# A change to a kernel

A Trainium2 kernel in raw Bass. Each change is traced through the code before it is run; then its result is given, and at the end why.

## The inputs

From the reference program:

~~~python
D_MODEL = 2048
BATCH = 1
SEQ = 256
DEPTH = 2
HEAD_DIM = 128
GRID_W = 64
Q_BLOCK = 128
ROPE_THETA = 10000.0
EPS = 1e-6
A_HEADS = 4
A_KV_HEADS = 2
B_HEADS = 4
B_NOPE = 128
B_ROPE = 64
B_V = HEAD_DIM
B_Q_RANK = 384
B_KV_RANK = 256
C_HEADS = 4
C_KV_HEADS = 2
WINDOW = 128
D_HEADS = 4
D_HALF = HEAD_DIM // 2
N_BUCKETS = 32
MAX_DISTANCE = 128
N_BIAS_HEADS = C_HEADS + D_HEADS
D_FF = 4 * D_MODEL
N_MOD = 6
SPLIT_SIZES = (A_HEADS * HEAD_DIM, A_KV_HEADS * HEAD_DIM, A_KV_HEADS * HEAD_DIM,
               B_Q_RANK, B_KV_RANK, B_ROPE,
               C_HEADS * HEAD_DIM, C_KV_HEADS * HEAD_DIM, C_KV_HEADS * HEAD_DIM,
               D_HEADS * HEAD_DIM, D_HEADS * HEAD_DIM, D_HEADS * HEAD_DIM)
IN_COLS = sum(SPLIT_SIZES)
SPLIT_POINTS = tuple(int(v) for v in np.cumsum(SPLIT_SIZES)[:-1])
MIX_WIDTH = (A_HEADS + B_HEADS + C_HEADS + D_HEADS) * HEAD_DIM
kernel_name = 'hybrid_parallel_head_group_encoder'
_drawn_inputs = setup_inputs
def setup_inputs(seed: int = 0) -> dict:
    key = jax.random.key(seed)
    ks = jax.random.split(key, 21)
    def nrm(k, shape, scale):
        return jax.random.normal(k, shape, jnp.float32) * scale
    def gain(k, shape):
        return 1.0 + 0.02 * jax.random.normal(k, shape, jnp.float32)
    return {
        'x': nrm(ks[0], (BATCH, SEQ, D_MODEL), 1.0),
        'c': nrm(ks[1], (BATCH, D_MODEL), 1.0),
        'w_ada': nrm(ks[2], (DEPTH, D_MODEL, N_MOD * D_MODEL), 0.5 * D_MODEL ** -0.5),
        'b_ada': nrm(ks[3], (DEPTH, N_MOD * D_MODEL), 0.02),
        'norm1': gain(ks[4], (DEPTH, D_MODEL)),
        'w_in': nrm(ks[5], (DEPTH, D_MODEL, IN_COLS), D_MODEL ** -0.5),
        'a_q_norm': gain(ks[6], (DEPTH, HEAD_DIM)),
        'a_k_norm': gain(ks[7], (DEPTH, HEAD_DIM)),
        'b_q_norm': gain(ks[8], (DEPTH, B_Q_RANK)),
        'b_kv_norm': gain(ks[9], (DEPTH, B_KV_RANK)),
        'b_w_uq': nrm(ks[10], (DEPTH, B_Q_RANK, B_HEADS * (B_NOPE + B_ROPE)), B_Q_RANK ** -0.5),
        'b_w_ukv': nrm(ks[11], (DEPTH, B_KV_RANK, B_HEADS * (B_NOPE + B_V)), B_KV_RANK ** -0.5),
        'c_sink': nrm(ks[12], (DEPTH, C_HEADS), 1.0),
        'd_lambda': nrm(ks[13], (DEPTH, 4, D_HALF), 0.1),
        'd_sub_norm': gain(ks[14], (DEPTH, HEAD_DIM)),
        'w_out': nrm(ks[15], (DEPTH, MIX_WIDTH, D_MODEL), MIX_WIDTH ** -0.5),
        'norm2': gain(ks[16], (DEPTH, D_MODEL)),
        'w_ff1': nrm(ks[17], (DEPTH, D_MODEL, D_FF), D_MODEL ** -0.5),
        'w_ff2': nrm(ks[18], (DEPTH, D_FF, D_MODEL), D_FF ** -0.5),
        'rel_bias': nrm(ks[19], (N_BUCKETS, N_BIAS_HEADS), 0.5),
        'final_norm': gain(ks[20], (D_MODEL,)),
    }
def setup_inputs(seed=0):
    import zlib
    import numpy as np
    out = dict(_drawn_inputs(seed))
    spreads = {}
    factors = {'norm1': 8.0,
     'a_q_norm': 8.0,
     'a_k_norm': 8.0,
     'b_q_norm': 8.0,
     'b_kv_norm': 8.0,
     'b_w_uq': 2.945,
     'c_sink': 8.0,
     'd_lambda': 8.0,
     'd_sub_norm': 8.0,
     'norm2': 4.598,
     'final_norm': 2.866}
    for name, (base, spread) in spreads.items():
        noise = np.random.default_rng([zlib.crc32(name.encode()), seed]).standard_normal(out[name].shape)
        drawn = base * np.exp(spread * noise) if base else spread * noise
        out[name] = __import__('jax').numpy.asarray(drawn.astype(out[name].dtype))
    for name, factor in factors.items():
        out[name] = (out[name] * factor).astype(out[name].dtype)
    return out
~~~

## The kernel

This version passes the check below. Parts that the changes do not touch are left out, as marked.

~~~python
import math
from contextlib import ExitStack
import concourse.bass as bass
from concourse import mybir
F32 = mybir.dt.float32
F32R = mybir.dt.float32r
ALU = mybir.AluOpType
ACT = mybir.ActivationFunctionType
AX_X = mybir.AxisListType.X
P = 128
SEQ = 256
TOK = SEQ // P
D = 2048
KT = D // P
DEPTH = 2
N_MOD = 6
HD = 128
EPS = 1e-6
COLS = 512
STEPS = KT // 2
# ... lines 21 to 24 left out
GROUPS = 4
GROUP_BLOCKS = 8
GSTEPS = GROUP_BLOCKS * STEPS
R0, R1 = 0, 1
W_IN_BLOCKS = [(1024, 512, R0, 0), (1536, 192, R0, 512),
               (2752, 512, R1, 0), (3264, 512, R1, 512), (3776, 512, R1, 1024),
               (0, 512, R0, 0), (512, 512, R0, 512),
               (1728, 512, R1, 0), (2240, 512, R1, 512)]
N_IN = len(W_IN_BLOCKS)
N_OUT = D // COLS
MIX_STEPS = (N_IN + N_OUT) * STEPS
LAYER_TILES = MIX_STEPS + GROUPS * GSTEPS
W_OUT_ROWS = [4, 6, 12, 14, 0, 2, 8, 10]
B_QR, B_KVR, B_NOPE, B_ROPE = 384, 256, 128, 64
HEADS = [(g, i) for g in "BDAC" for i in range(4)]
ROW_TILE = {"A": 0, "B": 4, "C": 8, "D": 12}
SCALE = {"A": HD ** -0.5, "B": (B_NOPE + B_ROPE) ** -0.5, "C": HD ** -0.5, "D": (HD // 2) ** -0.5}
LAM_INIT = [0.8 - 0.6 * math.exp(-0.3 * l) for l in range(DEPTH)]
MASKED = -3.0e38
ADA_LAYER = N_MOD * D // COLS
ADA_FIRST = 2 * D // COLS
ADA_MIX = [(8, 12), (36, 8)]
ADA_MLP = [(20, 4), (44, 1)]
# ... lines 48 to 59 stand in the diff
    return sums
def ada_stores(at, lag):
    return {q + lag: b for q, b in ada_sums(at).items()}
def ada_loads(at, lead):
    loads = {}
    for tile in range(len(at) // 2):
        loads.setdefault(max(0, at[2 * tile] - lead), []).append(tile)
    return loads
C_IDENT, C_FLIP, C_ACOS, C_ASIN, C_SCOS, C_SSIN, C_END = 0, 128, 256, 512, 768, 896, 1024
# ... lines 69 to 81 stand in the diff
        jobs[STEPS * (b + 1)].append(("evac_in", b))
    jobs[17] += [("b_squares", 0), ("b_rstd", 0)]
    jobs[18] += [("b_scale", 0)]
    jobs[19] += [("b_t", 0)]
    for u in range(7):
# ... lines 87 to 100 stand in the diff
            if g == "D" and stage == "out":
# ... lines 102 to 114 stand in the diff
        staged = sorted((x for x in jobs[s] if x[0] in LAGS), key=lambda x: x[1])
        order[s] = [x for x in fixed if x[0] != "gate_row"] + staged + \
                   [x for x in fixed if x[0] == "gate_row"]
    return order
JOBS = make_jobs()
S0, S1, TB, OB = range(4)
UP_BANK = [S0, S1, TB, S0, S1, TB, S0]
QK_BANK = [S0, S1, TB, S0]
def banks_of(kind, arg):
# ... lines 124 to 129 left out
    if kind == "qk_t":
        return [QK_BANK[arg[1]]]
    if kind == "scores":
        return [S0, S1] if HEADS[arg][0] == "D" else [arg % 2]
    if kind in ("probs_t", "d_t", "gate_row"):
        return [TB]
    if kind in ("pv", "ada_columns"):
        return [OB]
    return []
SETUP_USES = {S0: 2, S1: 2, TB: 1, OB: 0}
FLIP_BANKS = [S0, S1, TB, S0, S1, TB, S0, S1]
class Uses:
    def __init__(self):
        self.at = {}
        n = {S0: 0, S1: 0, TB: 0, OB: 0}
        def use(key, banks):
            self.at[key] = [(b, n[b]) for b in banks]
            for b in banks:
                n[b] += 1
        use(("setup", "t"), [S0])
        use(("setup", "par"), [S1])
        use(("setup", "bias0"), [TB])
        use(("setup", "bias1"), [S1])
        for h in range(8):
            use(("setup", "flip", h), [FLIP_BANKS[h]])
        for a in range(ADA_FIRST):
            use(("ada", a), [OB])
        for l in range(DEPTH):
            for u in range(8):
# ... lines 159 to 168 stand in the diff
            for b in (S0, S1):
                n[b] += GROUPS * 4
            first, count = ADA_MLP[l]
            for b in range(GROUPS * count):
                use(("ada", first + b), [OB])
            for j in range(4):
                use(("gate2_row", l, j), [TB])
USES = Uses().at
def build(nc, a):
    ctx = ExitStack()
    with ctx:
# ... lines 180 to 183 left out
        x = sb("x", [P, TOK, D])
# ... lines 185 to 187 left out
        mid_lo = sb("mid_lo", [P, KT, SEQ], F32R)
        w_raw = sb("w_raw", [P, W_SLOTS, 2, COLS])
        w_hi = sb("w_hi", [P, S_SLOTS, 2, COLS], F32R)
        w_lo = sb("w_lo", [P, S_SLOTS, 2, COLS], F32R)
        stage = sb("stage", [P, ADA_MIX_SLOTS * 2 * COLS + 11 * SEQ])
        ada_raw = stage[:, 0:ADA_SLOTS * 2 * COLS].rearrange("p (s t n) -> p s t n", s=ADA_SLOTS, t=2)
        qk = stage[:, ADA_MIX_SLOTS * 2 * COLS:].rearrange("p (h n) -> p h n", h=11)
        proj = sb("proj", [P, 5120])
        bias = sb("bias", [P, 8, 384])
        b_up_w = sb("b_up_w", [P, 3 * 768 + 2 * 1024])
        ada_acc = sb("ada_acc", [P, 2, COLS])
        probs_all = sb("probs_all", [P, 3 * COLS])
        rope_buf = sb("rope_buf", [P, 2, 768])
        consts = sb("consts", [P, C_END])
        mods = sb("mods", [P, DEPTH, N_MOD * KT])
        par_t = sb("par_t", [P, Q_END + DEPTH * N_MOD * KT])
        gains = sb("gains", [P, DEPTH, 2, HD])
        sink = sb("sink", [P, DEPTH * 4])
        cs = sb("cs", [P, KT])
        stats = sb("stats", [P, ST_END])
# ... lines 208 to 215 left out
        region = [proj[:, 0:2048].rearrange("p (t n) -> p t n", t=TOK),
                  proj[:, 2048:5120].rearrange("p (t n) -> p t n", t=TOK)]
        gate_row = proj[:, 0:D]
        hidden = proj[:, 2048:4096].rearrange("p (q t n) -> p q t n", q=2, t=TOK)
        added = proj[:, 4096:5120].rearrange("p (t n) -> p t n", t=TOK)
# ... lines 221 to 229 left out
        probs_t = probs_all[:, 2 * COLS:].rearrange("p (t n) -> p t n", t=TOK)
# ... lines 231 to 256 left out
        w_used = sem("w_used")
        act_evac = sem("act_evac")
# ... lines 259 to 276 left out
        a_squares = sem("a_squares")
        a_ready = sem("a_ready")
# ... lines 279 to 285 left out
        head_lo = sem("head_lo")
# ... lines 287 to 296 left out
        def evac_of(l, i):
            if i < N_IN:
                return act_evac, ACT_EVACS * l + 2 * (i + 1)
            if i < N_IN + N_OUT:
                return dve_evac, DVE_EVACS * l + 2 * (i - N_IN + 1)
            return ff_evac_of(l, 0, i - N_IN - N_OUT)
# ... lines 303 to 312 left out
        def value_of(h):
            g, i = HEADS[h]
            if g == "B":
                return b_v[:, :, HD * i:HD * (i + 1)]
            if g == "D":
                return region[R1][:, :, 1024 + HD * i:1024 + HD * (i + 1)]
            first = {"A": 768, "C": 768}[g] + HD * (i // 2)
            return region[R0 if g == "A" else R1][:, :, first:first + HD]
        def ada_use(blk):
            return USES["ada", blk][0][1]
        def ada_slot(where, tile):
            return tile % ADA_PHASES[where][2]
        ADA_PHASES = {}
        landed = [0] * ADA_SLOTS
        for where, first, count, slots in [("setup", 0, ADA_FIRST, ADA_SLOTS)] + [
                phase for l in range(DEPTH) for phase in (
                    (f"mix{l}", *ADA_MIX[l], ADA_MIX_SLOTS),
                    (f"mlp{l}", ADA_MLP[l][0], GROUPS * ADA_MLP[l][1], ADA_SLOTS))]:
            ADA_PHASES[where] = (first, list(landed), slots)
            for slot in range(slots):
                landed[slot] += 16 * count * STEPS // slots
        def ada_landed_count(where, blk, tile):
            first, before, slots = ADA_PHASES[where]
            per = 16 * STEPS // slots
            return blk * per + (before[tile % slots] - first * per + 16 * (tile // slots + 1))
        def last_ada_before(k):
            return ada_use([7, 19, 31, 43][k]) + 1
        block = ctx.enter_context(nc.Block())
        @block.sync
        def _(sp):
            def load_w(l, n, source, width=COLS, slot=None):
                total = LAYER_TILES * l + n
                if not (isinstance(total, int) and total < W_SLOTS):
                    sp.wait_ge(w_hi_ready, total - W_SLOTS + 1)
                    sp.wait_ge(w_lo_ready, total - W_SLOTS + 1)
                sp.dma_start(w_raw[:, slot, :, 0:width], source).then_inc(w_landed[slot], 16)
            def mix_tile(l, n):
                b, s = divmod(n, STEPS)
                if b < N_IN:
                    c0, width = W_IN_BLOCKS[b][0:2]
                    w = a["w_in"][l].rearrange("(t p) n -> p t n", p=P)
# ... lines 354 to 360 stand in the diff
                n = MIX_STEPS + g * GSTEPS + q
                if i < 4:
                    w = a["w_ff1"][l].rearrange("(t p) n -> p t n", p=P)
                    source = w[:, 2 * s:2 * s + 2, bass.ds(g * (4 * COLS) + i * COLS, COLS)]
                else:
                    w = a["w_ff2"][l].rearrange("(t p) n -> p t n", p=P)
                    source = w[:, bass.ds(g * KT + 2 * s, 2), COLS * (i - 4):COLS * (i - 3)]
                load_w(l, n, source, COLS, q % W_SLOTS)
            def load_ada(where, blk, j, l, tile):
                slot = ada_slot(where, tile)
                first, _, slots = ADA_PHASES[where]
                if isinstance(blk, int) and blk and blk == first and tile < ADA_MIX_SLOTS:
                    slots = ADA_MIX_SLOTS
                if not (isinstance(blk, int) and blk == 0 and tile < slots):
                    sp.wait_ge(ada_acc_done, blk * (2 * STEPS) + 2 * (tile - slots + 1))
                w = a["w_ada"][l].rearrange("(p t) n -> p t n", t=KT)
                sp.dma_start(ada_raw[:, slot], w[:, 2 * tile:2 * tile + 2, bass.ds(j * COLS, COLS)]
                             ).then_inc(ada_landed[slot], 16)
            sp.dma_start(cs[:, :], a["c"][0].rearrange("(p t) -> p t", t=KT)).then_inc(c_landed, 16)
            for b in range(ADA_FIRST):
                for s in range(STEPS):
# ... lines 382 to 387 left out
            def mlp_group(l, g, last):
                first, count = ADA_MLP[l]
                loads = ada_loads(ADA_MLP_AT[l], 1)
                for q in range(GSTEPS):
                    for tile in loads.get(q, ()):
                        i, s = divmod(tile, STEPS)
                        blk = g * count + (first + i)
                        al = 0 if isinstance(blk, int) and blk < ADA_LAYER else 1
                        if isinstance(blk, int) and blk == ADA_MLP[l][0] and s == ADA_MIX_SLOTS:
                            for b, k in USES[l, "scores", 15]:
                                sp.wait_ge(full[b], k + 1)
                        load_ada(f"mlp{l}", blk, g * count + (first + i - ADA_LAYER * al), al, s)
                    if q + W_SLOTS < GSTEPS:
                        ff_tile(l, g, q + W_SLOTS)
                    elif not last:
# ... lines 403 to 431 left out
            for t in range(TOK):
                sp.wait_ge(x_new, 16 * DEPTH + t + 1)
# ... lines 434 to 436 left out
        def _(act):
            chain = [0]
            def link(ins):
                chain[0] += 1
                ins.then_inc(act_prev, 1)
                act.wait_ge(act_prev, chain[0])
            def split(l, n, slot_n, width=COLS):
                total = LAYER_TILES * l + n
                act.wait_ge(w_landed[slot_n % W_SLOTS], landed_count(l, n, slot_n))
                if not (isinstance(total, int) and total < S_SLOTS):
                    act.wait_ge(w_used, total - S_SLOTS + 1)
# ... lines 448 to 525 left out
            def job(l, kind, arg):
                if kind == "evac_in":
                    c0, width, r, d0 = W_IN_BLOCKS[arg]
                    act.wait_ge(w_used, LAYER_TILES * l + STEPS * (arg + 1))
# ... lines 530 to 534 left out
                    if arg == 5:
                        b, k = USES[l, "pv", 3][0]
                        act.wait_ge(full[b], k + 1)
                    if arg == 7:
                        b, k = USES[l, "pv", 7][0]
                        act.wait_ge(full[b], k + 1)
                    for t in range(TOK):
                        act.activation(region[r][:, t, d0:d0 + width],
                                       mm[2 * (arg % 2) + t][:, 0:width], ACT.Copy
                                       ).then_inc(act_evac, 1)
                elif kind == "b_scale":
                    act.wait_ge(b_rstd, l + 1)
                    for t in range(TOK):
                        for i, (c, w) in enumerate(((0, B_QR), (B_QR, B_KVR))):
                            act.activation(region[R0][:, t, c:c + w], region[R0][:, t, c:c + w],
                                           ACT.Copy, scale=stats[:, ST_B + 2 * i + t:ST_B + 2 * i + t + 1]
                                           ).then_inc(b_scaled, 1)
                elif kind == "b_up":
                    b, k = USES[l, "b_up", arg][0]
                    act.wait_ge(full[b], k + 1)
                    if arg == 2:
                        if l:
                            act.wait_ge(a_ready, l)
                        act.activation(rope_buf[:, 0, :].rearrange("p (t h n) -> p t h n", t=2, h=6)[:, :, 0:4],
                                       bank[b][:, :].rearrange("p (t h n) -> p t h n", t=2, h=4),
                                       ACT.Copy).then_inc(read[b], 1)
                    else:
# ... lines 562 to 566 left out
                        if arg == 0:
                            act.wait_ge(ada_acc_done, 16 * ADA_MIX[l][0])
                        if arg == 5:
                            act.wait_ge(rope_done, 2 * l + 1)
                        act.activation(dst, src, ACT.Copy).then_inc(read[b], 1)
                elif kind == "b_rope_t":
                    for i, (b, k) in enumerate(USES[l, "b_rope_t", 0]):
                        act.wait_ge(full[b], k + 1)
                        if i == 0:
                            act.activation(qk[:, 8:10], bank[b][:, :].rearrange("p (h n) -> p h n", h=2),
                                           ACT.Copy).then_inc(read[b], 1)
# ... lines 578 to 587 stand in the diff
                elif kind == "qk_t":
                    g, i = arg
                    b, k = USES[l, "qk_t", arg][0]
                    act.wait_ge(full[b], k + 1)
                    act.activation(qk[:, 2 * i:2 * i + 2], bank[b][:, :].rearrange("p (h n) -> p h n", h=2),
                                   ACT.Copy).then_inc(read[b], 1)
                elif kind == "exp":
                    h, (g, i) = arg, HEADS[arg]
                    act.wait_ge(nmax_ready, 16 * l + h + 1)
                    maps = range(2) if g == "D" else [h % 2]
                    if g in "AB" and h >= 2:
                        b, k = USES[l, "probs_t", h - 2 if g == "B" or h > 9 else 7][0]
                        act.wait_ge(full[b], k + 1)
                    for n, m in enumerate(maps):
# ... lines 602 to 611 left out
                    if g == "C":
                        act.activation(head_stat(h, 12, 2), head_stat(h, 14, 2), ACT.Exp
                                       ).then_inc(exp_ready, 1)
                elif kind == "probs_t":
                    b, k = USES[l, "probs_t", arg][0]
                    act.wait_ge(full[b], k + 1)
                    if arg or l:
                        pb, pk = USES[l, "pv", arg - 1][0] if arg else USES[l - 1, "pv", 15][0]
                        act.wait_ge(full[pb], pk + 1)
                    act.activation(probs_t, bank[b][:, :].rearrange("p (t n) -> p t n", t=TOK),
                                   ACT.Copy).then_inc(read[b], 1)
                elif kind == "out":
                    g, i = HEADS[arg]
                    b, k = USES[l, "pv", arg][0]
                    act.wait_ge(full[b], k + 1)
                    act.activation(mid_hi[:, ROW_TILE[g] + i, :], bank[b][:, 0:SEQ], ACT.Copy
# ... lines 628 to 646 left out
                elif kind == "d_t":
# ... lines 648 to 650 left out
                    act.activation(mid_hi[:, ROW_TILE["D"] + i, :], d_f32, ACT.Copy).then_inc(head_hi, 1)
# ... lines 652 to 663 left out
            def mlp_group(l, g, base, final=False):
                last = final and l + 1 == DEPTH
                for q in range(GSTEPS + 1):
# ... lines 667 to 669 left out
                    if s == 0 and 1 <= i <= 4:
                        act.wait_ge(w_used, base + LAYER_TILES * l + STEPS * i)
                        for t in range(TOK):
                            act.activation(hidden[:, (i - 1) % 2, t, :],
                                           mm[2 * ((N_IN + N_OUT + i - 1) % 2) + t][:, :], ACT.Relu
                                           ).then_inc(act_evac, 1)
                    if s == 1 and 1 <= i <= 4:
                        for t in range(TOK):
                            hid = hidden[:, (i - 1) % 2, t, :]
                            act.wait_ge(act_evac, ff_evac_of(l, g, i - 1)[1] - 1 + t)
# ... lines 680 to 711 left out
        def _(dve):
            chain = [0]
            def link(ins):
                chain[0] += 1
                ins.then_inc(dve_prev, 1)
                dve.wait_ge(dve_prev, chain[0])
# ... lines 718 to 720 left out
            def split(l, n, slot_n, width=COLS):
                dve.wait_ge(w_hi_ready, LAYER_TILES * l + n + 1)
# ... lines 723 to 726 left out
            def ada_op(where, blk, i, o, reduced):
# ... lines 728 to 733 left out
                if o == 0:
                    if reduced is not None:
                        dve.wait_ge(full[OB], reduced)
# ... lines 737 to 742 left out
            def ada_store(k, l, j4):
                dve.wait_ge(full[OB], k + 1)
                dve.tensor_tensor(mods[:, l, bass.ds(j4, 4)], bank[OB][:, 0:4],
                                  par_t[:, bass.ds(j4 + (Q_END + 96 * l), 4)], ALU.add).then_inc(read[OB], 1)
# ... lines 747 to 773 left out
            def norm(k):
# ... lines 775 to 779 left out
                dve.wait_ge(read[OB], i)
                q = (Q_NORM1, Q_NORM2)[second] + KT * l
                scale = mods[:, l, KT * (3 * second + 1):KT * (3 * second + 2)]
                dve.scalar_tensor_tensor(out=coef[:, :], in0=scale, scalar=1.0, in1=par_t[:, q:q + KT],
                                         op0=ALU.add, op1=ALU.mult).then_inc(coef_ready, 1)
                dve.wait_ge(coef_ready, k + 1)
                def lo(u):
                    j, t = divmod(u, TOK)
                    dve.wait_ge(in_hi_ready, 8 * k + u + 1)
                    at = (slice(None), slice(4 * j, 4 * j + 4), slice(P * t, P * (t + 1)))
                    dve.tensor_tensor(in_lo[at], h_f32[:, u % 2, :].rearrange("p (k n) -> p k n", k=4),
                                      in_hi[at].bitcast(F32), ALU.subtract).then_inc(in_lo_ready, 1)
                for u in range(8):
# ... lines 793 to 797 left out
                    dve.tensor_tensor(h_f32[:, u % 2, :].rearrange("p (k n) -> p k n", k=4),
                                      bank[b][:, :].rearrange("p (k n) -> p k n", k=4),
                                      coef[:, 4 * j:4 * j + 4].unsqueeze(2).broadcast_to([P, 4, P]),
                                      ALU.mult).then_inc(read[b], 1)
# ... lines 802 to 804 left out
            def job(l, kind, arg):
                if kind == "b_squares":
                    dve.wait_ge(act_evac, evac_of(l, 1)[1])
                    if l:
                        dve.wait_ge(a_ready, l)
# ... lines 810 to 830 left out
                elif kind == "rowmax":
# ... lines 832 to 862 left out
                    else:
                        k = 2 * len(maps)
                        dve.tensor_scalar(nm[:, 0:k], mx[:, 0:k], -SCALE[g] if g in "AB" else -1.0, None,
                                          ALU.mult).then_inc(nmax_ready, 1)
                elif kind == "normalise":
# ... lines 868 to 877 left out
                    k = 4 if g == "D" else 2
                    link(dve.reciprocal(total[:, 0:k], total[:, 0:k]))
                    if g == "D":
                        link(dve.tensor_scalar(total[:, 2:4], total[:, 2:4], lam[:, 12 + l:13 + l], None,
                                               ALU.mult))
                        for t in range(TOK):
                            mark(dve.tensor_scalar(probs[:, 0, t, :], probs[:, 0, t, :], total[:, t:t + 1],
                                                   None, ALU.mult))
                        dve.wait_ge(dve_prev, chain[0])
                        for t in range(TOK):
                            ins = dve.scalar_tensor_tensor(out=probs[:, 0, t, :], in0=probs[:, 1, t, :],
                                                           scalar=total[:, 2 + t:3 + t], in1=probs[:, 0, t, :],
                                                           op0=ALU.mult, op1=ALU.add)
                    else:
                        for t in range(TOK):
                            ins = dve.tensor_scalar(probs[:, h % 2, t, :], probs[:, h % 2, t, :],
                                                    total[:, t:t + 1], None, ALU.mult)
                    ins.then_inc(probs_ready, 1)
                elif kind == "out":
                    g, i = HEADS[arg]
                    b, k = USES[l, "pv", arg][0]
                    dve.wait_ge(head_hi, 16 * l + arg + 1)
                    r = ROW_TILE[g] + i
                    dve.tensor_tensor(mid_lo[:, r, :], bank[b][:, 0:SEQ], mid_hi[:, r, :].bitcast(F32),
                                      ALU.subtract).then_inc(read[b], 1)
                elif kind == "d_t":
# ... lines 904 to 906 left out
                    if i:
                        dve.wait_ge(head_lo, 4 * l + i)
                    dve.tensor_scalar(d_f32, bank[b][:, 0:SEQ], par_t[:, Q_DSUB + l:Q_DSUB + l + 1],
                                      1.0 - LAM_INIT[l], ALU.mult, ALU.mult).then_inc(read[b], 1)
                    dve.wait_ge(head_hi, 16 * l + arg + 1)
                    r = ROW_TILE["D"] + i
                    dve.tensor_tensor(mid_lo[:, r, :], d_f32, mid_hi[:, r, :].bitcast(F32), ALU.subtract
                                      ).then_inc(head_lo, 1)
                elif kind == "update_x":
                    update_x(l, *arg)
            def update_x(l, j, k):
                chunk = slice(COLS * j, COLS * (j + 1))
# ... lines 919 to 925 stand in the diff
                    if j:
                        dve.wait_ge(x_new, x_events(l, False, j - 1) - 1 + t)
                    dve.tensor_tensor(added[:, t, :], mm[2 * ((N_IN + j) % 2) + t][:, :],
                                      gate_row[:, chunk], ALU.mult).then_inc(dve_evac, 1)
                else:
                    dve.wait_ge(dve_evac, DVE_EVACS * l + 2 * j + 1 + t)
                    dve.tensor_tensor(x[:, t, chunk], x[:, t, chunk], added[:, t, :], ALU.add
                                      ).then_inc(x_new, 1)
            def add_products(l, g, base, j, t):
                chunk = slice(COLS * j, COLS * (j + 1))
                i = 4 + j
                product = mm[2 * ((N_IN + N_OUT + i) % 2) + t][:, :]
                if t == 0:
                    dve.wait_ge(w_used, base + LAYER_TILES * l + STEPS * (i + 1))
# ... lines 940 to 949 left out
            def gate_sum(l, j, t):
                chunk = slice(COLS * j, COLS * (j + 1))
# ... lines 952 to 954 left out
                ins = dve.tensor_tensor(y[t][:, chunk], y[t][:, chunk], bank[b][:, :], ALU.mult)
# ... lines 956 to 960 left out
            def add_sum(l, j, t):
                chunk = slice(COLS * j, COLS * (j + 1))
# ... lines 963 to 970 left out
            def mlp_group(l, g, base, final=False):
                last = final and l + 1 == DEPTH
                first, count = ADA_MLP[l]
                at = ADA_MLP_AT[l]
                stores = ada_stores(at, 2)
                for q in range(GSTEPS + 1):
# ... lines 977 to 979 left out
                    if s in (3, 4) and 1 <= i <= 4:
# ... lines 981 to 983 left out
                        dve.tensor_tensor(mid_lo[:, r:r + 2, :],
# ... lines 985 to 1000 left out
                    for o in range(len(at)):
                        if at[o] == q:
                            b = o // KT
                            blk = g * count + (first + b)
                            k = g * count + (ada_use(first) + b)
                            early = isinstance(g, int) and g == 0 and b < 2
                            reduced = ada_use(first - 1) + 1 if early else k if count == 1 else k - 1
                            ada_op(f"mlp{l}", blk, b, o % KT, reduced)
                    if q in stores:
                        b = stores[q]
                        blk = g * count + (first + b)
                        al = 0 if isinstance(blk, int) and blk < ADA_LAYER else 1
                        ada_store(g * count + (ada_use(first) + b), al,
                                  (g * count + (first + b - ADA_LAYER * al)) * 4)
            split(0, 0, 0)
            split(0, 1, 1)
            for l in range(DEPTH):
                norm(2 * l)
                first, count = ADA_MIX[l]
                at = ADA_MIX_AT[l]
                stores = mix_sums(l)
                for n in range(MIX_STEPS + 1):
# ... lines 1023 to 1037 stand in the diff
                    mlp_group(l, g, MIX_STEPS + g * GSTEPS)
                mlp_group(l, GROUPS - 1, MIX_STEPS + (GROUPS - 1) * GSTEPS, True)
            dve.wait_ge(x_squared, 8 * (2 * DEPTH + 1))
            dve.tensor_reduce(stats[:, ST_END - 4:ST_END - 2], sq_sum[:, :, :], AX_X, ALU.add
                              ).then_inc(sq_summed, 1)
            dve.wait_ge(rstd_ready, 2 * DEPTH + 1)
            dve.wait_ge(up_w_landed, 16 * (2 * DEPTH + 1))
            for t in range(TOK):
                dve.scalar_tensor_tensor(out=x[:, t, :], in0=x[:, t, :], scalar=rstd[:, t:t + 1],
                                         in1=final_gain, op0=ALU.mult, op1=ALU.mult).then_inc(x_new, 1)
        @block.gpsimd
        def _(pool):
            chain = [0]
            def link(ins):
                chain[0] += 1
                ins.then_inc(pool_prev, 1)
                pool.wait_ge(pool_prev, chain[0])
            def root(out, src, n, inverse_count):
                link(pool.tensor_scalar(src, src, inverse_count, EPS, ALU.mult, ALU.add))
                return pool.tensor_tensor(out, src, halves[:, 0:n], ALU.pow)
            def norm_root(k):
                pool.wait_ge(sq_summed, k + 2)
                s = stats[:, ST_END - 4:ST_END - 2]
                root(rstd[:, :], s, TOK, 1.0 / D).then_inc(rstd_ready, 1)
# ... lines 1062 to 1065 left out
            link(pool.affine_select(out=c_bias, in_=c_bias, compare_op=ALU.is_ge, fill=MASKED, base=0,
# ... lines 1067 to 1069 left out
            def norm(k):
                norm_root(k)
                l, second = divmod(k, 2)
                for u in range(8):
# ... lines 1074 to 1078 left out
                    pool.tensor_tensor(h, h, shift.unsqueeze(2).broadcast_to([P, 4, P]), ALU.add
                                       ).then_inc(h_shifted, 1)
            for l in range(DEPTH):
                norm(2 * l)
                pool.wait_ge(b_squares, 4 * (l + 1))
                s = stats[:, ST_B + 4:ST_B + 8]
                link(pool.tensor_scalar(s[:, 0:2], s[:, 0:2], 1.0 / B_QR, EPS, ALU.mult, ALU.add))
                link(pool.tensor_scalar(s[:, 2:4], s[:, 2:4], 1.0 / B_KVR, EPS, ALU.mult, ALU.add))
                pool.tensor_tensor(stats[:, ST_B:ST_B + 4], s, halves[:, 0:4], ALU.pow).then_inc(b_rstd, 1)
                v = rope_buf[:, 0, :].rearrange("p (t h n) -> p t h n", t=2, h=6)
                w = rope_buf[:, 1, :].rearrange("p (t h n) -> p t h n", t=2, h=6)
# ... lines 1090 to 1093 left out
                for h in (4, 5):
                    link(pool.tensor_copy(v[:, :, h, :], region[R0][:, :, B_QR + B_KVR:B_QR + B_KVR + B_ROPE]))
                half = B_ROPE // 2
                for t in range(TOK):
                    def over(x2, c0, c1, heads=6):
                        return x2[:, t, c0:c1].unsqueeze(1).broadcast_to([P, heads, c1 - c0])
                    link(pool.tensor_tensor(w[:, t, :, 0:half], v[:, t, :, half:], over(sin, 0, half), ALU.mult))
                    link(pool.tensor_tensor(w[:, t, :, half:], v[:, t, :, 0:half], over(sin, half, 2 * half),
                                            ALU.mult))
# ... lines 1103 to 1125 stand in the diff
                        for lo, hi in ((0, 32), (32, 0)):
                            link(pool.tensor_tensor(
                                w[:, :, m + lo:m + lo + 32], v[:, :, m + hi:m + hi + 32],
                                sin[:, t, f, lo:lo + 32].unsqueeze(1).broadcast_to([P, 6, 32]), ALU.mult))
                    link(pool.tensor_tensor(v, v, cos[:, t, :].unsqueeze(1).broadcast_to([P, 6, HD]), ALU.mult))
                    pool.tensor_tensor(v, v, w, ALU.add).then_inc(pool_prev, 1)
                    chain[0] += 1
                pool.wait_ge(pool_prev, chain[0])
                pool.tensor_copy(stats[:, ST_END - 2:ST_END - 1], halves[:, 0:1]).then_inc(a_ready, 1)
                norm(2 * l + 1)
            norm_root(2 * DEPTH)
        @block.tensor
        def _(pe):
# ... lines 1139 to 1156 left out
            def ada_columns(k, par, done):
                own(OB, k)
                pe.wait_ge(ada_acc_done, done)
                for c in range(4):
                    ins = pe.matmul(bank[OB][:, c:c + 1], ada_acc[:, par, P * c:P * (c + 1)], ones[:, 0:1],
                                    start=(c == 0), stop=True, skip_group_check=True)
                ins.then_inc(full[OB], 1)
            for blk in range(ADA_FIRST):
                ada_columns(blk, blk % 2, 16 * (blk + 1))
            def step(total, slot_n, hi, lo, rows, width, pair, first, last):
# ... lines 1167 to 1177 left out
                ins.then_inc(w_used, 1)
# ... lines 1179 to 1193 left out
            def job(l, kind, arg):
# ... lines 1195 to 1239 left out
                elif kind == "b_rope_t":
                    pe.wait_ge(rope_done, 2 * (l + 1))
                    v = rope_buf[:, 0, :].rearrange("p (t h n) -> p t (h n)", t=2, h=6)
# ... lines 1243 to 1245 left out
                            own(b, k)
                        for t in range(TOK):
                            c = SEQ * (n % 2) + P * t
                            ins = transpose(bank[b][:, c:c + P], v[:, t, P * n:P * (n + 1)])
                        if n:
                            ins.then_inc(full[b], 1)
                elif kind == "qk_t":
# ... lines 1253 to 1264 stand in the diff
                            c = HD * (2 * i + n)
                            ins = transpose(bank[b][:, SEQ * n + P * t:SEQ * n + P * (t + 1)],
                                            r[:, t, c:c + HD])
                    ins.then_inc(full[b], 1)
                elif kind == "scores":
                    h, (g, i) = arg, HEADS[arg]
                    if i == 0:
                        keys = {"B": [(l, "b_up", u) for u in range(5)] + [(l, "b_rope_t", 0)],
                                "D": [(l, "qk_t", ("D", u)) for u in range(4)],
                                "A": [(l, "qk_t", ("A", u)) for u in range(3)],
                                "C": [(l, "qk_t", ("C", u)) for u in range(3)]}[g]
# ... lines 1276 to 1278 left out
                    for n, (b, k) in enumerate(uses):
                        own(b, k)
                        for t in range(TOK):
# ... lines 1282 to 1288 left out
                            elif g == "D":
# ... lines 1290 to 1296 left out
                elif kind == "probs_t":
# ... lines 1298 to 1301 left out
                    m = 0 if g == "D" else h % 2
# ... lines 1303 to 1307 left out
                elif kind == "pv":
                    h, (g, i) = arg, HEADS[arg]
                    b, k = uses[0]
                    own(b, k)
                    tb, tk = USES[l, "probs_t", h][0]
                    pe.wait_ge(read[tb], tk + 1)
                    v = value_of(h)
                    if g == "B" and i == 0:
# ... lines 1316 to 1321 stand in the diff
                                ins = pe.matmul(bank[b][:, P * t:P * (t + 1)],
                                                probs_t[:, kt, P * t:P * (t + 1)], v[:, kt, :],
                                                start=(kt == 0), stop=(kt == 1))
                    else:
                        for kt in range(TOK):
                            ins = pe.matmul(bank[b][:, 0:SEQ], v[:, kt, :], probs_t[:, kt, :],
                                            start=(kt == 0), stop=(kt == 1))
                    ins.then_inc(full[b], 1)
                elif kind == "d_t":
                    b, k = uses[0]
                    own(b, k)
                    pb, pk = USES[l, "pv", arg][0]
# ... lines 1334 to 1337 left out
                elif kind == "gate_row":
                    b, k = uses[0]
                    if arg == 0:
                        pe.wait_ge(read[OB], gate_known(l))
                    gate_chunk(b, k, l, 2, arg)
            def gate_known(l):
                return ada_use(ADA_LAYER * l + 11) + 1
            def main_bank_free(sv):
                s, v = sv
                pe.wait_ge(s, v)
            for l in range(DEPTH):
                norm(2 * l)
# ... lines 1350 to 1355 stand in the diff
                                main_bank_free(evac_of(l, i - 2))
                            elif l:
                                main_bank_free(ff_evac_of(l - 1, GROUPS - 1, 6 + i))
                        if n == 0:
                            pe.wait_ge(in_lo_ready, 16 * l + 8)
                        if i == N_IN and s == 0:
                            pe.wait_ge(head_lo, 4 * (l + 1))
                        if i == N_IN and s >= 4:
                            b, k = USES[l, "pv", 9 + 2 * (s - 4)][0]
                            pe.wait_ge(read[b], k + 1)
                        total = LAYER_TILES * l + n
                        if i < N_IN:
                            step(total, n, in_hi, in_lo, 2 * s, W_IN_BLOCKS[i][1], i % 2, s == 0,
                                 s == STEPS - 1)
# ... lines 1370 to 1380 stand in the diff
                    sums = ada_sums(ADA_MLP_AT[l])
                    for q in range(GSTEPS):
                        i, s = divmod(q, STEPS)
                        if s == 0:
                            if i >= 2:
                                main_bank_free(ff_evac_of(l, g, i - 2))
                            else:
                                main_bank_free((dve_evac, g * 8 + (DVE_EVACS * l + 2 * N_OUT - 2 * (1 - i))))
# ... lines 1389 to 1393 left out
                        total = base + LAYER_TILES * l + q
                        src = (in_hi, in_lo) if i < 4 else (mid_hi, mid_lo)
                        step(total, q, *src, 2 * s, COLS, (N_IN + N_OUT + i) % 2, s == 0,
                             s == STEPS - 1)
                        if q in sums:
                            b = sums[q]
                            ada_columns(g * count + (ada_use(first) + b), b % 2,
                                        (g * count + (first + b + 1)) * 16)
# ... lines 1402 to 1411 left out
                        if final and i >= 4 and s == 6:
                            b, k = USES["gate2_row", l, i - 4][0]
                            pe.wait_ge(read[OB], ada_use(ADA_LAYER * l + 20 + i - 4) + 1)
                            gate_chunk(b, k, l, 5, i - 4)
                mlp_group(0, MIX_STEPS)
                with pe.Fori(1, GROUPS - 1) as g:
                    mlp_group(g, MIX_STEPS + g * GSTEPS)
                mlp_group(GROUPS - 1, MIX_STEPS + (GROUPS - 1) * GSTEPS, True)
# ... lines 1420 to 1440 left out
        for at, n in ((C_ACOS, 0), (C_ASIN, 1)):
# ... lines 1442 to 1470 left out
~~~

## The check

Each version is built for the chip and then run in the instruction-level simulator with its race detector on. The run must end, and the outputs must be finite and agree with the reference within bounds. A version can fail by a data race, a semaphore race, a deadlock, NaN or inf, wrong values, a read of memory that it has not written, or a refusal by the build. The simulator fills memory that was never written with NaN and refuses most reads of bytes that still belong to an earlier tile.

## Change 1, to the kernel above

~~~diff
--- before.py
+++ after.py
@@ -48,12 +48,12 @@
 def ada_steps(blocks, first, span):
     ops = 2 * STEPS * blocks
     return [first + o * span // ops for o in range(ops)]
-ADA_MIX_AT = [ada_steps(ADA_MIX[l][1], 0, 98) for l in range(DEPTH)]
+ADA_MIX_AT = [ada_steps(ADA_MIX[l][1], 0, 99) for l in range(DEPTH)]
 ADA_MLP_AT = [ada_steps(ADA_MLP[0][1], 2, 58), ada_steps(ADA_MLP[1][1], 2, 36)]
 def ada_sums(at, taken=()):
     sums = {}
     for b in range(len(at) // (2 * STEPS)):
-        q = at[2 * STEPS * b + 2 * STEPS - 1] + 1
+        q = at[2 * STEPS * b + 2 * STEPS - 1] + 2
         while q in taken:
             q += 1
         sums[q] = b
@@ -69,13 +69,16 @@
 Q_NORM1, Q_NORM2, Q_BQ, Q_BKV, Q_DSUB, Q_END = 0, 32, 64, 70, 74, 76
 ST_HEAD, ST_END = 16, 16 * 16 + 64
 ST_B, ST_A, ST_D = 256, 264, 288
-HEAD_START = [29, 31, 33, 35, 42, 45, 48, 51, 65, 67, 68, 70, 73, 74, 75, 76]
-LAGS = {"scores": 0, "rowmax": 0, "exp": 1, "normalise": 2, "probs_t": 3, "pv": 4, "out": 4,
+HEAD_START = [29, 31, 33, 35, 40, 43, 46, 49, 63, 65, 67, 69, 74, 76, 77, 79]
+LAGS = {"scores": 0, "rowmax": 0, "exp": 1, "normalise": 1, "probs_t": 3, "pv": 4, "out": 4,
         "d_norm": 5, "d_t": 6}
-LAGS_LAST = {"scores": 0, "rowmax": 0, "exp": 0, "normalise": 1, "probs_t": 1, "pv": 2, "out": 2}
+W_OUT_ORDER = [(0, s) for s in range(6)] + [(1, s) for s in range(6)] + [(0, 6), (0, 7), (1, 6), (1, 7)] \
+    + [(b, s) for b in (2, 3) for s in range(STEPS)]
+W_OUT_END = [N_IN * STEPS + W_OUT_ORDER.index((b, STEPS - 1)) + 1 for b in range(N_OUT)]
 def mix_sums(l):
     d = [HEAD_START[h] for h in range(len(HEADS)) if HEADS[h][0] == "D"]
-    return ada_sums(ADA_MIX_AT[l], [s + k for s in d for k in range(LAGS["pv"], LAGS["d_norm"])])
+    return ada_sums(ADA_MIX_AT[l], [s + k for s in d
+                                     for k in range(LAGS["pv"] + 1, LAGS["d_norm"] + 1)])
 def make_jobs():
     jobs = {s: [] for s in range(MIX_STEPS + 1)}
     for b in range(N_IN):
@@ -87,14 +90,17 @@
         jobs[21 + u].append(("b_up", u))
     jobs[24].append(("b_rope", 0))
     jobs[28].append(("b_rope_t", 0))
-    jobs[40] += [("qk_t", ("D", 0)), ("qk_t", ("D", 1))]
-    jobs[41] += [("qk_t", ("D", 2)), ("qk_t", ("D", 3))]
-    jobs[58] += [("a_squares", 0)]
-    jobs[63] += [("qk_t", ("A", 0)), ("qk_t", ("A", 1))]
-    jobs[64] += [("qk_t", ("A", 2))]
-    jobs[72] += [("qk_t", ("C", 0)), ("qk_t", ("C", 1)), ("qk_t", ("C", 2))]
+    jobs[37] += [("qk_t", ("D", 0)), ("qk_t", ("D", 1))]
+    jobs[38] += [("qk_t", ("D", 2)), ("qk_t", ("D", 3))]
+    jobs[50] += [("a_squares", 0)]
+    jobs[57] += [("a_squares", 1)]
+    jobs[61] += [("qk_t", ("A", 0)), ("qk_t", ("A", 1))]
+    jobs[62] += [("qk_t", ("A", 2))]
+    jobs[70] += [("qk_t", ("C", 0))]
+    jobs[71] += [("qk_t", ("C", 1))]
+    jobs[73] += [("qk_t", ("C", 2))]
     for h, (g, _) in enumerate(HEADS):
-        lags = LAGS_LAST if g == "C" else LAGS
+        lags = LAGS
         for stage, lag in sorted(lags.items(), key=lambda x: x[1]):
             if g != "D" and stage in ("d_norm", "d_t"):
                 continue
@@ -102,13 +108,13 @@
                 continue
             jobs[HEAD_START[h] + lag].append((stage, h))
     for j in range(4):
-        jobs[76 + j].append(("gate_row", j))
+        jobs[80 + j].append(("gate_row", j))
     for j in range(N_OUT):
-        end = STEPS * (N_IN + j + 1)
+        end = W_OUT_END[j]
         for k in range(4):
-            jobs[min(end + k, MIX_STEPS)].append(("update_x", (j, k)))
+            jobs[min(end + k // 2, MIX_STEPS)].append(("update_x", (j, k)))
         for t in range(TOK):
-            jobs[min(end + 4 + t, MIX_STEPS)].append(("square_x", (j, t)))
+            jobs[min(end + 2, MIX_STEPS)].append(("square_x", (j, t)))
     order = {}
     for s in jobs:
         fixed = [x for x in jobs[s] if x[0] not in LAGS]
@@ -159,10 +165,10 @@
                 use(("norm", 2 * l, u), [u % 2])
             sums = mix_sums(l)
             for s in range(MIX_STEPS + 1):
+                if s in sums:
+                    use(("ada", ADA_MIX[l][0] + sums[s]), [OB])
                 for kind, arg in JOBS[s]:
                     use((l, kind, arg), banks_of(kind, arg))
-                if s in sums:
-                    use(("ada", ADA_MIX[l][0] + sums[s]), [OB])
             for u in range(8):
                 use(("norm", 2 * l + 1, u), [u % 2])
             self.at["mlp", l] = dict(n)
@@ -354,7 +360,8 @@
                     load_w(l, n, w[:, 2 * s:2 * s + 2, c0:c0 + width], width, n % W_SLOTS)
                 else:
                     w = a["w_out"][l].rearrange("(t p) n -> p t n", p=P)
-                    c0, r = COLS * (b - N_IN), W_OUT_ROWS[s]
+                    j, s = W_OUT_ORDER[n - N_IN * STEPS]
+                    c0, r = COLS * j, W_OUT_ROWS[s]
                     load_w(l, n, w[:, r:r + 2, c0:c0 + COLS], COLS, n % W_SLOTS)
             def ff_tile(l, g, q):
                 i, s = divmod(q, STEPS)
@@ -578,10 +585,11 @@
                         else:
                             act.activation(qk[:, 10], bank[b][:, 0:SEQ], ACT.Copy).then_inc(read[b], 1)
                 elif kind == "a_squares":
-                    act.wait_ge(head_lo, 4 * (l + 1))
+                    act.wait_ge(act_evac, evac_of(l, 5 + arg)[1])
                     for t in range(TOK):
-                        for h in range(6):
-                            act.activation(rope_buf[:, t, HD * h:HD * (h + 1)],
+                        for h in (range(4), range(4, 6))[arg]:
+                            r = ROW_TILE["AC"[arg]] + h % 4
+                            act.activation(mid_lo[:, r, HD * t:HD * (t + 1)],
                                            region[R0][:, t, HD * h:HD * (h + 1)], ACT.Square,
                                            accum_out=stats[:, ST_A + 6 * t + h:ST_A + 6 * t + h + 1]
                                            ).then_inc(a_squares, 1)
@@ -919,7 +927,7 @@
                 t = k % TOK
                 if k < TOK:
                     if k == 0:
-                        dve.wait_ge(w_used, LAYER_TILES * l + STEPS * (N_IN + j + 1))
+                        dve.wait_ge(w_used, LAYER_TILES * l + W_OUT_END[j])
                         if j == 0:
                             b, u = USES[l, "gate_row", 3][0]
                             dve.wait_ge(read[b], u + 1)
@@ -1023,15 +1031,15 @@
                     m = n + S_SLOTS
                     if n < MIX_STEPS:
                         split(l, m, m, block_width(l, min(m // STEPS, N_IN + N_OUT)))
+                    if n in stores:
+                        b = first + stores[n]
+                        ada_store(ada_use(b), b // ADA_LAYER, 4 * (b % ADA_LAYER))
                     for kind, arg in JOBS[n]:
                         job(l, kind, arg)
                     for o in range(len(at)):
                         if at[o] == n:
                             b = first + o // KT
                             ada_op(f"mix{l}", b, b, o % KT, ada_use(b - 2) + 1)
-                    if n in stores:
-                        b = first + stores[n]
-                        ada_store(ada_use(b), b // ADA_LAYER, 4 * (b % ADA_LAYER))
                 norm(2 * l + 1)
                 mlp_group(l, 0, MIX_STEPS)
                 with dve.Fori(1, GROUPS - 1) as g:
@@ -1103,23 +1111,28 @@
                     link(pool.tensor_tensor(v[:, t], v[:, t], over(cos, 0, 2 * half), ALU.mult))
                     ins = pool.tensor_tensor(v[:, t], v[:, t], w[:, t], ALU.add)
                     ins.then_inc(rope_done, 1)
+                def a_scale(h0, h1, t, n):
+                    v = region[R0][:, t, HD * h0:HD * h1].rearrange("p (h n) -> p h n", n=HD)
+                    s = stats[:, ST_A + 6 * t + h0:ST_A + 6 * t + h1]
+                    link(root(s, s, h1 - h0, 1.0 / HD))
+                    link(pool.tensor_tensor(v, v, s.unsqueeze(2).broadcast_to([P, h1 - h0, HD]), ALU.mult))
+                    link(pool.tensor_tensor(v, v, gains[:, l, n, :].unsqueeze(1).broadcast_to([P, h1 - h0, HD]),
+                                            ALU.mult))
                 for i in range(4):
                     pool.wait_ge(d_squares, 2 * (4 * l + i + 1))
                     s = stats[:, ST_D + 2 * i:ST_D + 2 * i + 2]
                     root(s, s, 2, 1.0 / HD).then_inc(d_rstd, 1)
+                    if i >= 2:
+                        pool.wait_ge(a_squares, 12 * l + 4 * (i - 1))
+                        a_scale(0, 4, i - 2, 0)
                 pool.wait_ge(a_squares, 12 * (l + 1))
-                s = stats[:, ST_A:ST_A + 12]
-                link(root(s, s, 12, 1.0 / HD))
+                for t in range(TOK):
+                    a_scale(4, 6, t, 1)
+                pool.wait_ge(head_lo, 4 * (l + 1))
                 cos = consts[:, C_ACOS:C_ASIN].rearrange("p (t n) -> p t n", t=2)
                 sin = consts[:, C_ASIN:C_SCOS].rearrange("p (t h n) -> p t h n", t=2, h=2)
                 for t in range(TOK):
                     v = region[R0][:, t, 0:768].rearrange("p (h n) -> p h n", h=6)
-                    link(pool.tensor_tensor(v, v, s[:, 6 * t:6 * t + 6].unsqueeze(2).broadcast_to([P, 6, HD]),
-                                            ALU.mult))
-                    for n, (h0, h1) in enumerate(((0, 4), (4, 6))):
-                        link(pool.tensor_tensor(v[:, h0:h1], v[:, h0:h1],
-                                                gains[:, l, n, :].unsqueeze(1).broadcast_to([P, h1 - h0, HD]),
-                                                ALU.mult))
                     w = rope_buf[:, t, :].rearrange("p (h n) -> p h n", h=6)
                     for f in range(2):
                         m = 64 * f
@@ -1253,12 +1266,10 @@
                     g, i = arg
                     b, k = uses[0]
                     own(b, k)
-                    if i == 0:
-                        if g == "A":
-                            pe.wait_ge(a_ready, l + 1)
-                        else:
-                            last = {"D": 4, "C": 8}[g]
-                            pe.wait_ge(act_evac, evac_of(l, last)[1])
+                    if g == "A":
+                        pe.wait_ge(a_ready, l + 1)
+                    else:
+                        pe.wait_ge(act_evac, evac_of(l, {"D": 2, "C": 7}[g] + i // 2)[1])
                     r = region[R0 if g == "A" else R1]
                     for n in range(2):
                         for t in range(TOK):
@@ -1316,6 +1327,8 @@
                         for u in (5, 6):
                             vb, vk = USES[l, "b_up", u][0]
                             pe.wait_ge(read[vb], vk + 1)
+                    if g == "D" and i == 0:
+                        pe.wait_ge(act_evac, evac_of(l, 4)[1])
                     if g == "D":
                         for t in range(TOK):
                             for kt in range(TOK):
@@ -1350,6 +1363,9 @@
                 sums = mix_sums(l)
                 for n in range(MIX_STEPS + 1):
                     i, s = divmod(n, STEPS)
+                    if N_IN <= i < N_IN + N_OUT:
+                        i, s = W_OUT_ORDER[n - N_IN * STEPS]
+                        i += N_IN
                     if n < MIX_STEPS:
                         if s == 0:
                             if i >= 2:
@@ -1370,11 +1386,11 @@
                         else:
                             step(total, n, mid_hi, mid_lo, W_OUT_ROWS[s], COLS, i % 2, s == 0,
                                  s == STEPS - 1)
-                    for kind, arg in JOBS[n]:
-                        job(l, kind, arg)
                     if n in sums:
                         b = ADA_MIX[l][0] + sums[n]
                         ada_columns(ada_use(b), b % 2, 16 * (b + 1))
+                    for kind, arg in JOBS[n]:
+                        job(l, kind, arg)
                 norm(2 * l + 1)
                 def mlp_group(g, base, final=False):
                     first, count = ADA_MLP[l]
~~~

### Trace

1. Hunks, in order.
 - `ADA_MIX_AT` span 98→99; `ada_sums` offset +1→+2 (mix and MLP).
 - `HEAD_START`, `LAGS["normalise"]`=1, `LAGS_LAST` gone; `W_OUT_ORDER`, `W_OUT_END`; taken steps become s+5.
 - Job steps: D `qk_t` 37/38, `a_squares` 50/57, A `qk_t` 61/62, C `qk_t` 70/71/73, `gate_row` 80–83, `update_x`/`square_x` by `W_OUT_END`.
 - `Uses`, DVE and PE: the ada column sum goes before the jobs (bank OB).
 - SP: w_out tiles loaded in the new order.
 - ACT: `a_squares` split, scratch moved from `rope_buf` to `mid_lo`, wait moved from `head_lo` to `act_evac`.
 - DVE: `update_x` waits `W_OUT_END[j]`, and stores move.
 - Pool: `a_scale` early, `head_lo` wait moved here.
 - PE: `qk_t` waits per block; a new D value wait; w_out index mapping.

2. Ada in the mix, l=0: 12 blocks, 192 ops, `at[o]=o*99//192`. Block 0 ends at o=15, step 7, sum at 9. Block 5 ends at o=95, step 48, sum at 50. Block 11 ends at o=191, step 98, sum at 100, inside 104. For l=1 the last is 127*99//128=98, again 100. Block b overwrites its parity after waiting `ada_use(b-2)+1` in absolute block numbering. A full block of about 8 steps lies between, while the sum trails by 2 or 3, so DVE never waits on a later PE step.

3. Ada in the MLP, l=0: last op 2+63*58//64=59, sum 61, store 63. PE runs q to 63 and DVE to 64, so none is dropped. For l=1: 35, 37, 39; all fit.

4. Can the column sum land in OB while a D head's output is there? D pv is at s+4, `d_norm` at s+5. The sum now runs before the jobs, so at s+4 it precedes pv, and at s+5 it would fall between pv and `d_norm`. Taken steps 45, 48, 51, 54 exclude exactly that. `Uses`, DVE and PE all moved together, so the use numbers agree in order. The old rule let a sum follow the jobs of s+5, the mirror of the new one at s+6. The `d_norm` body is left out.

5. w_out order: indices 0–5 are (0,0..5), 6–11 (1,0..5), 12–13 (0,6),(0,7), 14–15 (1,6),(1,7). `W_OUT_END` = 86, 88, 96, 104. SP uses `W_OUT_ORDER[n - N_IN * STEPS]` for column and row; PE remaps i and s from the same list, while weight slots stay by n. Loads and matmuls therefore agree.

6. Two accumulation groups are open at once, j=0 (i=9) and j=1 (i=10). The Trainium skill says a second `first_mm` in the same bank and quadrant would clear the other's bits. `i % 2` selects pair 1 and pair 0, so they use different `mm` tensors. At n=78, i=10 waits `evac_of(l, 8)`, done by ACT at 72. At n=88, i=11 waits j=0's evacuation, which DVE issues at 86; at n=96, i=12 waits j=1's, at 88. No cycle forms.

7. Are mix rows ready? n=76 (s=4) waits pv 9 (issued at 69), n=77 pv 11 (73), n=84 pv 13 (80), n=85 pv 15 (83). The wait is on `read[b]`, incremented by DVE after it writes `mid_lo`, which itself follows `head_hi`. j=1's steps 78–83 read only rows already awaited, and 86/87 follow 84/85.

8. `update_x` j=0 at 86 writes `added` = proj 4096:5120, which overlaps C values in R1, t=1. `w_used` reaching 86 counts step 85, issued after pv 15 at 83, and the skill says matmuls start and complete in program order. `gate_row` 3 is at 83, before 86. Updates k=2,3 land at end+1 and squares at end+2; at 104 everything follows in list order. `gate_row` writes R0 after A's last pv at 73, on the far side of a PE gate matmul.

9. `a_squares` scratch: rows 0–3 for q, and for h=4,5 rows 8,9, columns 128t onward; all twelve pieces are disjoint and inside [KT, 256]. Who else holds those rows? In layer 1, PE's ff2 reads of layer 0 must end first: ACT has passed the `w_used` wait of `evac_in` 5. DVE's `out` for A and C writes rows 0–3 and 8–11 later, behind a_squares → Pool → `a_ready` → PE `qk_t` A. Row 8 is overwritten before w_out reads it. ACT already writes F32R through `mid_hi`, so the dtype is accepted.

10. `a_squares` counts: arg 0 gives 4 for t=0 then 4 for t=1; arg 1 gives 4; total 12. Pool at i=2 waits 12l+4 and scales t=0; at i=3 12l+8 and t=1; then 12(l+1) for k columns 512:768. Sources: `evac_of(l,5)` covers R0 0:512 and `evac_of(l,6)` 512:1024. While Pool scales t=0, ACT reads t=1 and writes other stats columns; block 6's evacuation touches 512 and up. ST_A ends at 276, below ST_D at 288. Every step of `a_scale` is linked, inner `tensor_scalar` included.

11. Does Pool block a D head? `a_squares` 0 sits at ACT step 50, ahead of `d_norm` of head 6 (51) and head 7 (54), and waits only on ACT's own evacuations. Pool publishes `d_rstd` 3 after the i=2 scaling, which needs nothing later. The removed ACT `head_lo` wait guarded `rope_buf`; Pool's `pool.wait_ge(head_lo, 4 * (l + 1))` now precedes its first rope write there.

12. PE `qk_t` for D: i=0,1 read R1 0:512 (block 2), i=2,3 512:1024 (block 3); `2 + i//2` matches. D values 1024:1536 are block 4, evacuated at 40, awaited before pv of head 4 at 44. For C: i=0,1 block 7 (step 64), i=2 block 8 (72), `qk_t` at 73; C values 768:1024 are also block 8. Writing `qk` at 37 follows head 3's scores at 35 on PE, and 70 follows head 11's at 69.

13. Softmax timing. D spacing stays 3, so `probs_t` of h shares a step with the next scores and sorts first by head. C starts 74, 76, 77, 79: `probs_t` 77, 79, 80, 82, pv 78, 80, 81, 83. Head 14's `rowmax` at 77 can need `probs_t` 12, also at 77, whose normalise was at 75. The exact C wait in `rowmax` is left out; a wait on `probs_t` 12 would be met, since PE at 77 needs only DVE work of step 75 or before. ACT's `probs_t` 14 waits pv 13, at 80 and sorted earlier.

14. TB at the end: `probs_t` 14 (80), gate 0, gate 1 (81), `probs_t` 15 (82), gate 2, gate 3. `JOBS` gives PE and ACT the same order, and each ownership wait meets an earlier ACT read. `qk_t` C2 on TB at 73 follows `probs_t` 11 at 72; C1 on S1 at 71 follows exp 11 at 70.

15. No fault emerges. The riskiest new access is ACT's square scratch in `mid_lo`, closed by the `evac_in` wait on `w_used` before it and by `pe.wait_ge(a_ready, l + 1)` after it. What remains is the unprinted aliasing and waits in `rowmax`, `d_norm` and `square_x`. The forecast is a pass.

Verdict before the run: it passes the check (chance of passing: 80 in 100).

### Result

The version passed the check.

## Why change 1 passed

A near version failed with a data race:

~~~text
RaceCondition: Single-core race (core 0)
READ(proj) without proper synchronization with prior op WRITE(proj) which is Activation instruction #188, but this READ is only synchronized with Activation instructions through #181.
Prior Instruction I-4027 : ACT Activation out=[dt.float32@proj_set+4864:[[5120, 128], [1, 128]], dt.float32@stats_set+272:[[320, 128], [1, 1]]] in=[dt.float32@proj_set+1280:[[5120, 128], [1, 128]], 0, 1, 0] func=ActivationFunctionType.Square  update:S[a_squares]++1
[cut]
~~~

From that version to this one:

~~~diff
--- before.py
+++ after.py
@@ -586,9 +586,9 @@
                             act.activation(qk[:, 10], bank[b][:, 0:SEQ], ACT.Copy).then_inc(read[b], 1)
                 elif kind == "a_squares":
-                    if arg:
-                        act.wait_ge(a_squares, 12 * l + 8)
+                    act.wait_ge(act_evac, evac_of(l, 5 + arg)[1])
                     for t in range(TOK):
                         for h in (range(4), range(4, 6))[arg]:
-                            act.activation(added[:, t, HD * (h % 4):HD * (h % 4 + 1)],
+                            r = ROW_TILE["AC"[arg]] + h % 4
+                            act.activation(mid_lo[:, r, HD * t:HD * (t + 1)],
                                            region[R0][:, t, HD * h:HD * (h + 1)], ACT.Square,
                                            accum_out=stats[:, ST_A + 6 * t + h:ST_A + 6 * t + h + 1]
~~~

The easiest place to break was the scratch output of the squares, which nobody reads but which must fall on free bytes. This version writes `mid_lo[:, r, HD * t:HD * (t + 1)]`, rows 0 to 3, 8 and 9. Later writers of those rows stand behind `a_squares`, Pool's `a_ready` and PE's `pe.wait_ge(a_ready, l + 1)`; earlier ff2 reads stand behind the `w_used` wait of `evac_in` 5.

The near version wrote `added[:, t, HD * (h % 4):HD * (h % 4 + 1)]`. The message's output offset 4864 is t=1, h=2 (stats 264+6+2=272). The same bytes are `region[R1]` t=1 from column 1280, because 3584+1280=4864. That is exactly `value_of` for D's third head. Its `pv` is at step 46+4=50, the step of the first squares job.

The message cuts the reader's name; likely it is that `pv`. It waits for its `probs_t` read, at ACT step 49, and not for `a_squares`. Seven squares end at #188, which fits a reader ordered only through #181.

The deciding rule comes from the message: a read must be ordered with the prior write. Here the D values also had to survive. The other differing line, `act.wait_ge(act_evac, evac_of(l, 5 + arg)[1])`, orders the squares after their source; this message does not test it.

On a chip. No chip run of this version is shown, and a pass in the simulator leaves that open.

The trace in hindsight. The forecast was right. Step 9 decided it, by following the earlier and later users of the `mid_lo` rows; step 8 had noted that `added` overlaps R1 at t=1, but only for the C values.

Step 2 is false in "the sum trails by 2 or 3": no mix sum lands on 45, 48, 51 or 54, so each trails its last op by 2. Its "about 8 steps" holds for layer 0; layer 1 has about 12.

Steps 4 and 13 leave `d_norm` and `rowmax` open, and step 14's "each ownership wait meets an earlier ACT read" rests on left-out lines, the gate-row reads among them. The pass settles these for the simulator's check only.

To carry over. When a throwaway output moves earlier in a schedule, map its bytes onto every view of the buffer, as with `added` and the D values in `region[R1]`, and find the wait that orders it against the last reader of those bytes.
